# A change to a kernel

A Trainium2 kernel in raw Bass for eight cores. Each change is traced through the code before it is run; then its result is given, and at the end why.

## The inputs

From the reference program:

~~~python
D_MODEL = 1024
BATCH = 8
SEQ = 2048
DEPTH = 1
D_MIX = 2 * D_MODEL
D_A = D_MIX // 2
D_B = D_MIX - D_A
A_GROUPS = 8
A_GROUP_DIM = D_A // A_GROUPS
A_CHUNK = 128
B_HEADS = 4
B_DK = D_B // 2 // B_HEADS
B_DV = D_B // B_HEADS
B_GATE_RANK = 16
B_GATE_TAU = 16.0
B_CHUNK = 64
D_IN = 3 * D_A + 2 * B_HEADS * B_DK + 2 * D_B + B_GATE_RANK
EPS = 1e-6
def setup_inputs(seed: int = 0) -> dict:
    key = jax.random.key(seed)
    ks = jax.random.split(key, 13)
    f32 = jnp.float32
    nrm = lambda k, shp, sc: jax.random.normal(k, shp, f32) * sc
    return {
        "x": jax.random.normal(ks[0], (BATCH, SEQ, D_MODEL), f32),
        "pre_norm_g": 1.0 + nrm(ks[1], (DEPTH, D_MODEL), 0.02),
        "w_in": nrm(ks[2], (DEPTH, D_MODEL, D_IN), D_MODEL ** -0.5),
        "w_a2": nrm(ks[3], (DEPTH, B_GATE_RANK, B_HEADS * B_DK), B_GATE_RANK ** -0.5),
        "b_a2": nrm(ks[4], (DEPTH, B_HEADS * B_DK), 0.1),
        "a_ln_g": 1.0 + nrm(ks[5], (DEPTH, D_A), 0.02),
        "a_ln_b": nrm(ks[6], (DEPTH, D_A), 0.02),
        "a_w_s": nrm(ks[7], (DEPTH, A_GROUPS, A_CHUNK, A_CHUNK), A_CHUNK ** -0.5),
        "a_b_s": 1.0 + nrm(ks[8], (DEPTH, A_GROUPS, A_CHUNK), 0.02),
        "b_norm_g": 1.0 + nrm(ks[9], (DEPTH, D_B), 0.02),
        "w_out": nrm(ks[10], (DEPTH, D_MIX, D_MODEL), D_MIX ** -0.5),
        "post_norm_g": 1.0 + nrm(ks[11], (DEPTH, D_MODEL), 0.02),
    }
~~~

## The kernel

This version passes the check below. Parts that the changes do not touch are left out, as marked.

~~~python
import math
import numpy as np
import concourse.bass as bass
import concourse.mybir as mybir
from concourse.bass_utils import run_bass_kernel_spmd
F32 = mybir.dt.float32
BF16 = mybir.dt.bfloat16
AF = mybir.ActivationFunctionType
ALU = mybir.AluOpType
D = 1024
SEQ = 2048
NT = SEQ // 128
D_IN = 6160
EPS = 1e-6
C_AU, C_AV, C_AG, C_Q, C_K, C_V, C_BG, C_LR = 0, 1024, 2048, 3072, 3584, 4096, 5120, 6144
WBLOCKS = [("lr", C_LR, 16), ("v0", C_V, 512), ("q", C_Q, 512), ("k", C_K, 512), ("v1", C_V + 512, 512),
           ("bg0", C_BG, 512), ("bg1", C_BG + 512, 512), ("av0", C_AV, 512), ("av1", C_AV + 512, 512),
           ("au0", C_AU, 512), ("au1", C_AU + 512, 512), ("ag0", C_AG, 512), ("ag1", C_AG + 512, 512)]
G = 4
K_ID, K_TRIL, K_END = 0, 128, 256
def host_consts():
    c = np.zeros((128, K_END), np.float32)
    c[:, K_ID:K_ID + 128] = np.eye(128, dtype=np.float32)
    j = np.arange(128)[:, None]
    i = np.arange(128)[None, :]
    c[:, K_TRIL:K_TRIL + 128] = (j <= i).astype(np.float32)
    return c
def relayout_w_in(w):
    w3 = w.reshape(8, 128, D_IN).transpose(1, 0, 2)
    parts = [w3[:, :, c0:c0 + n].reshape(128, 8 * n) for (k, c0, n) in WBLOCKS]
    return np.ascontiguousarray(np.concatenate(parts, axis=1))
def relayout_w_out(w):
    return np.ascontiguousarray(w.reshape(16, 128, 2, 512).transpose(1, 2, 0, 3)).reshape(128, 16 * D)
NB = 6
def list_of_uses(ntiles):
    uses = []
# ... lines 37 to 40 left out
    for t in range(G):
        uses += [("bg0", t), ("bg1", t)]
        uses += [("kv0", t), ("kv1", t)]
        uses += [("boT", t - 1)] if t else []
    uses += [("av0", 0), ("av1", 0), ("au0", 0), ("boT", G - 1), ("au1", 0)]
    for t in range(1, G):
        uses += [("av0", t), ("av1", t), ("sp0", t - 1), ("sp1", t - 1), ("ag0", t - 1), ("ag1", t - 1), ("au0", t), ("au1", t)]
    uses += [("ag0", G - 1), ("ag1", G - 1), ("sp0", G - 1), ("sp1", G - 1), ("lr", G), ("v0", G), ("gl", G)]
    for t in range(G, ntiles):
        more = t + 1 < ntiles
        uses += [("v0", t)] if t > G else []
        uses += [("v1", t), ("av0", t), ("av1", t)]
        uses += [("q", t), ("k", t), ("au0", t), ("au1", t)]
        uses += [("lr", t + 1)] if more else []
        uses += [("sc", t)]
        uses += [("sp0", t), ("sp1", t), ("bg0", t), ("bg1", t)]
        uses += [("kv0", t), ("kv1", t)] if more else []
        uses += [("ag0", t), ("ag1", t)]
        uses += [("gl", t + 1)] if more else []
    return uses + [("y0", ntiles - 1), ("y1", ntiles - 1), ("boT", ntiles - 1)]
def build_nc(ntiles=NT):
    nc = bass.Bass("TRN2", target_bir_lowering=False, dynamic_dma_scratch_size=4096)
    seq = ntiles * 128
    x = nc.dram_tensor("x", [seq, D], F32, kind="ExternalInput").ap()
    pre_g = nc.dram_tensor("pre_g", [128, 8], F32, kind="ExternalInput").ap()
    w_in = nc.dram_tensor("w_in", [128, 8 * D_IN], F32, kind="ExternalInput").ap()
    w_a2 = nc.dram_tensor("w_a2", [16, 512], F32, kind="ExternalInput").ap()
    b_a2 = nc.dram_tensor("b_a2", [128, 4], F32, kind="ExternalInput").ap()
    ln_g = nc.dram_tensor("ln_g", [128, 8], F32, kind="ExternalInput").ap()
    ln_b = nc.dram_tensor("ln_b", [128, 8], F32, kind="ExternalInput").ap()
    w_s = nc.dram_tensor("w_s", [128, 1024], F32, kind="ExternalInput").ap()
    b_s = nc.dram_tensor("b_s", [1, 1024], F32, kind="ExternalInput").ap()
    bn_g = nc.dram_tensor("bn_g", [128, 8], F32, kind="ExternalInput").ap()
    w_out = nc.dram_tensor("w_out", [128, 16 * D], F32, kind="ExternalInput").ap()
    post_g = nc.dram_tensor("post_g", [1, D], F32, kind="ExternalInput").ap()
    consts = nc.dram_tensor("consts", [128, K_END], F32, kind="ExternalInput").ap()
    out = nc.dram_tensor("out", [seq, D], F32, kind="ExternalOutput").ap()
    LNS = math.log(128.0 ** -0.5)
    TAU = 1.0 / 16
# ... lines 80 to 88 left out
    Qsb = sb("Qsb", [128, 8, 128], F32)
# ... lines 90 to 92 left out
    lng = sb("lng", [128, 8], F32)
# ... lines 94 to 101 left out
    NX = 2
# ... lines 103 to 105 left out
    usg = sb("usg", [128, 2048], F32)
    uT = usg[:, 0:1024].rearrange("p (g t) -> p g t", g=8)
    sgT = usg[:, 1024:2048].rearrange("p (g t) -> p g t", g=8)
    vg = sb("vg", [128, D], F32)
    bo = sb("bo", [128, D], BF16)
    sgB = sb("sgB", [128, D], F32)
# ... lines 112 to 114 left out
    edk = sb("edk", [128, 3072], F32)
    EX = sb("EX", [128, G + 1, 4, 2], F32)
# ... lines 117 to 125 left out
    aoT = sb("aoT", [128, 8, 128], BF16)
    t2 = sb("t2", [128, D], F32)
# ... lines 128 to 130 left out
    pb = [nc.alloc_psum_tensor(f"pb{i}", [128, 512], F32) for i in range(NB)]
    po = nc.alloc_psum_tensor("po", [128, 1024], F32)
    words = lambda home, a, n: home[:, a:a + n]
    half = lambda home, a, n: home[:, a:a + n // 2].bitcast(BF16)
    X_HOME = (2048, 3072, 7168, 6144)
# ... lines 136 to 142 left out
    odd = lambda t: t < G and t % 2 == 1
# ... lines 144 to 146 left out
    groups = lambda a: a.rearrange("p (g t) -> p g t", g=8)
    boT_ = [groups(half(edk, 1024 * t, 1024)) if t < G - 1 else boT[:, :, :] for t in range(ntiles)]
    aoT_ = [groups(half(edk, 1024 * t + 512, 1024)) if t < G - 1 else aoT[:, :, :] for t in range(ntiles)]
    sgB_ = [usg[:, 1024:2048] if odd(t) else sgB[:, :] for t in range(ntiles)]
    EX_ = [EX[:, min(t, G)] for t in range(ntiles)]
    squares = (sgB[:, :], vb[:, :], flat(boT), flat(aoT))
    sq_ = [squares[t] if t < G else hb[:, :] for t in range(ntiles)]
    hb_ = [bo if t in (1, 3) else hb for t in range(ntiles)]
    vn = bo
    t1 = t2[:, :].rearrange("p (g t) -> p g t", g=8)
    wTf = xn[:, :].rearrange("p (g t) -> p g t", g=8)
    wa2f = vg[:, 0:512]
    lrf = Qsb[:, 0, 0:64].bitcast(BF16).rearrange("p (c n) -> p c n", c=8)
    bsrow = pgB[0:1, :]
    te, ve, se, ge, sy = nc.tensor, nc.vector, nc.scalar, nc.gpsimd, nc.sync
    sem = nc.alloc_semaphore
# ... lines 163 to 177 left out
    FILL = {"wa2f": 1, "w_lr": 2, "keep": 3, "keep0": 4, "ones": 5, "scT tiles": 6}
# ... lines 179 to 182 left out
    s_qe, s_ke, s_kdT, s_kd, s_sc = sem("qeT_qfT"), sem("keT"), sem("kdT"), sem("kd"), sem("scT")
# ... lines 184 to 186 left out
    s_u, s_sgB, s_sgT = sem("u_halves"), sem("sgB_halves"), sem("sgT_halves")
    s_t1, s_u1, s_ao = sem("t1_halves"), sem("u_t1"), sem("aoT")
    s_o, s_sso, s_mso, s_ro, s_bo, s_boT = sem("o_banks"), sem("sso"), sem("mso"), sem("ro"), sem("bo"), sem("boT")
    s_bo1 = sem("bo_first_half")
    s_al, s_mh, s_yh = [sem(f"aoT_last_{i}") for i in range(2)], sem("y_last_mean_half"), sem("y_last_halves")
    s_y, s_ssy, s_msy, s_ry, s_yn, s_out = sem("y_psum"), sem("ssy"), sem("msy"), sem("ry"), sem("yn"), sem("out_tile")
    uses = list_of_uses(ntiles)
    number = {u: n for n, u in enumerate(uses)}
    claimed = [0]
    def read_by(what, t):
        return {"Q": (s_Q, t + 1), "hT": (s_hT, t + 1), "lr": (s_lrx, t + 1), "gl": (s_eg, t + 1),
                "v0": (s_v[0], t + 1), "v1": (s_v[1], t + 1), "boT": (s_boT, t + 1),
                "av0": (s_vg, 2 * t + 1), "av1": (s_vg, 2 * t + 2), "q": (s_qe, t + 1), "k": (s_kdT, t + 1),
                "au0": (s_u, 2 * t + 1), "au1": (s_u, 2 * t + 2), "kdT": (s_kd, t + 1), "sc": (s_sc, t + 1),
                "sp0": (s_t1, 2 * t + 1), "sp1": (s_t1, 2 * t + 2), "bg0": (s_sgB, 2 * t + 1), "bg1": (s_sgB, 2 * t + 2),
                "kv0": (s_St, 4 * t + 2), "kv1": (s_St, 4 * t + 4), "ag0": (s_sgT, 2 * t + 1), "ag1": (s_sgT, 2 * t + 2)}[what]
    def claim(what, t):
        n = number[what, t]
        assert n == claimed[0], (what, t)
        claimed[0] += 1
        if n >= NB:
            signal, count = read_by(*uses[n - NB])
            te.wait_ge(signal, count)
        return pb[n % NB]
    def done(what, t):
        return full[number[what, t] % NB]
    def filled(engine, what, t):
        n = number[what, t]
        engine.wait_ge(full[n % NB], n // NB + 1)
        return pb[n % NB]
    def wait_x(engine, t):
        if t < G:
            engine.wait_ge(ld_x[t], 16)
        else:
            engine.wait_ge(ld_xn, 16 * (t - G + 1))
    def sp_program():
        def load_xn(t):
            if t > G:
                sy.wait_ge(s_hb, t)
            sy.dma_start(out=xn_[t], in_=x[t * 128:(t + 1) * 128, :]).then_inc(ld_x[t] if t < G else ld_xn, 16)
        def load_xr(t):
            if t >= NX:
                sy.wait_ge(st_out[t % NX], 16 * (t // NX))
            sy.dma_start(out=xr[t % NX][:, :], in_=x[t * 128:(t + 1) * 128, :]).then_inc(ld_xr[t % NX], 16)
        def store(t):
            sy.wait_ge(s_out, t + 1)
            sy.dma_start(out=out[t * 128:(t + 1) * 128, :], in_=xr[t % NX][:, :]).then_inc(st_out[t % NX], 16)
# ... lines 234 to 278 left out
    def pe_program():
        def transposed_h(t):
            ptb = claim("hT", t)[:, :].bitcast(BF16).rearrange("p (c t) -> p c t", c=8)
            te.wait_ge(s_hb, t + 1)
            for c in range(8):
                ins = te.transpose(out=ptb[:, c, :], in_=hb_[t][:, c * 128:(c + 1) * 128], identity=identb[:, :])
            ins.then_inc(done("hT", t), 1)
        def by_token(what, t):
            hT = hTs[t % G]
            if t == 0:
                te.wait_ge(ld_w[what], 16)
            pt = claim(what, t)
            for c in range(8):
                ins = te.matmul(pt[:, :], lhsT=hT[:, c, :], rhs=wi[what][:, c, :], start=(c == 0), stop=(c == 7))
            ins.then_inc(done(what, t), 1)
        def by_feature(what, t):
            hT = hTs[t % G]
            if t == 0:
                te.wait_ge(ld_w[what], 16)
            pt = claim(what, t)
            for j in range(4):
                for c in range(8):
                    ins = te.matmul(pt[:, j * 128:(j + 1) * 128], lhsT=wi[what][:, c, j * 128:(j + 1) * 128],
                                    rhs=hT[:, c, :], start=(c == 0), stop=(c == 7))
            ins.then_inc(done(what, t), 1)
        def low_rank(t):
            hT = hTs[t % G]
            te.wait_ge(s_hT, t + 1)
            if t == 0:
                te.wait_ge(s_wlr, 1)
            plr = claim("lr", t)
            for c in range(8):
                g = 32 * (c % 4)
                ins = te.matmul(plr[g:g + 32, 0:128], lhsT=wi["lr"][:, c, :], rhs=hT[:, c, :], start=(c < 4), stop=(c >= 4), skip_group_check=True,
                                tile_position=(0, g))
            ins.then_inc(done("lr", t), 1)
        def gate(t):
            pgl = claim("gl", t)
            te.wait_ge(s_lrx, t + 1)
            for h in range(4):
                ins = te.matmul(pgl[:, h * 128:(h + 1) * 128], lhsT=wa2x[:, h * 128:(h + 1) * 128], rhs=lrx[:, :], start=True, stop=True)
            ins.then_inc(done("gl", t), 1)
        def keys_and_scores(t):
            te.wait_ge(s_kdT, t + 1)
            if t < G:
                pktb = claim("kdT", t)[:, :].bitcast(BF16)
                for h in range(4):
                    ins = te.transpose(out=pktb[:, h * 128:(h + 1) * 128], in_=kdT[:, h, :], identity=identb[:, :])
                ins.then_inc(done("kdT", t), 1)
            psc = claim("sc", t)
            for h in range(4):
                te.matmul(psc[0:64, h * 128:(h + 1) * 128], lhsT=keT[:, h, 0:64], rhs=qeT_[t][:, h, :], start=True, stop=True)
            for h in range(4):
                ins = te.matmul(psc[64:128, h * 128 + 64:(h + 1) * 128], lhsT=keT[:, h, 64:128], rhs=qfT_[t][:, h, :], start=True, stop=True)
            ins.then_inc(done("sc", t), 1)
        def spatial(t):
            te.wait_ge(s_vn, t + 1)
            for i in range(2):
                pt = claim(f"sp{i}", t)
                for j in range(4):
                    g = 4 * i + j
                    ins = te.matmul(pt[:, j * 128:(j + 1) * 128], lhsT=vn[:, g * 128:(g + 1) * 128], rhs=wTb[:, g, :], start=True, stop=True)
                ins.then_inc(done(f"sp{i}", t), 1)
        def attend(t):
            te.wait_ge(s_sc, t + 1)
            if t == 0:
                te.wait_ge(s_bsB, 2)
            te.wait_ge(s_v[0], t + 1)
            te.wait_ge(s_v[1], t + 1)
            if t >= G:
                te.wait_ge(s_yn, t)
            te.wait_ge(s_Sb, t + 1)
            for h in range(4):
                hc = slice(h * 256, (h + 1) * 256)
                if 0 < t < G and h % 2 == 0:
                    te.wait_ge(s_bo if h else s_bo1, t)
                te.matmul(po[:, hc], lhsT=scT_[t][:, h, :], rhs=vb_[t][:, hc], start=(h % 2 == 0), stop=False, skip_group_check=True)
                ins = te.matmul(po[:, hc], lhsT=qeT_[t][:, h, :], rhs=Sb[:, h, :], start=False, stop=True, skip_group_check=True)
                if h % 2 == 1:
                    ins.then_inc(s_o, 1)
            if t + 1 == ntiles:
                return
            if t < G:
                te.wait_ge(s_kd, t + 1)
            else:
                te.wait_ge(ld_kd, 16 * (t - G + 1))
            for i in range(2):
                pkv = claim(f"kv{i}", t)
                for h in (2 * i, 2 * i + 1):
                    ins = te.matmul(pkv[:, (h % 2) * 256:(h % 2 + 1) * 256], lhsT=kd_[t][:, h * 128:(h + 1) * 128],
                                    rhs=vb_[t][:, h * 256:(h + 1) * 256], start=True, stop=True)
                ins.then_inc(done(f"kv{i}", t), 1)
        def transposed_bo(t):
            pbtb = claim("boT", t)[:, :].bitcast(BF16).rearrange("p (c t) -> p c t", c=8)
            te.wait_ge(s_bo, t + 1)
            for c in range(8):
                ins = te.transpose(out=pbtb[:, c, :], in_=bo[:, c * 128:(c + 1) * 128], identity=identb[:, :])
            ins.then_inc(done("boT", t), 1)
        def output(t):
            if 0 < t < G:
                te.wait_ge(s_yn, t)
            if t >= G:
                te.wait_ge(s_bo, t + 1)
            te.wait_ge(s_ao, t + 1)
            for hh in range(2):
                if t == 0:
                    te.wait_ge(ld_wo[hh], 16)
                for fc in range(16):
                    if hh == 0 and fc == 8:
                        te.wait_ge(s_boT, max(t + 1, G))
                    lh = aoT_[t][:, fc, :] if fc < 8 else boT_[t][:, fc - 8, :]
                    ins = te.matmul(po[:, hh * 512:(hh + 1) * 512], lhsT=lh, rhs=wo[:, hh, fc, :], start=(fc == 0), stop=(fc == 15))
            ins.then_inc(s_y, 1)
# ... lines 392 to 405 left out
        def constant_part(i):
            if i == 0:
                te.wait_ge(s_wTf, 1)
            pt = claim("Q", i)
            for j in range(4):
                g = 4 * i + j
                ins = te.matmul(pt[:, j * 128:(j + 1) * 128], lhsT=ones[:, :], rhs=wTf[:, g, :], start=True, stop=True)
            ins.then_inc(done("Q", i), 1)
# ... lines 414 to 418 left out
        for hh in range(2):
# ... lines 420 to 455 left out
        transposed_bo(G - 1)
        by_feature("au1", 0)
        for t in range(1, G):
            by_token("av0", t)
            by_token("av1", t)
            spatial(t - 1)
            by_feature("ag0", t - 1)
            by_feature("ag1", t - 1)
            by_feature("au0", t)
            by_feature("au1", t)
        by_feature("ag0", G - 1)
        by_feature("ag1", G - 1)
        spatial(G - 1)
        low_rank(G)
        by_token("v0", G)
        gate(G)
        output(0)
        for t in range(G, ntiles):
# ... lines 474 to 483 left out
            if t == G:
                output(2)
            by_feature("au1", t)
            if more:
                low_rank(t + 1)
            keys_and_scores(t)
            if t == G:
                output(3)
            spatial(t)
            by_token("bg0", t)
            by_token("bg1", t)
            attend(t)
            by_feature("ag0", t)
            by_feature("ag1", t)
            if more:
                gate(t + 1)
        last_output(ntiles - 1)
    def act_program():
        def square_x(t):
            wait_x(se, t)
            se.activation(out=sq_[t], in_=xn_[t], func=AF.Square, accum_out=stx[:, t % 4, 0:1]).then_inc(s_ssx, 1)
        def copy_lr(t):
            plr = filled(se, "lr", t)
            se.copy(out=lrx[:, :], in_=plr[:, 0:128]).then_inc(s_lrx, 1)
        def log_decay(t):
            pgl = filled(se, "gl", t)
            for h in range(4):
                ins = se.activation(out=cs_[t][:, h, :], in_=pgl[:, h * 128:(h + 1) * 128], func=AF.Exp, scale=-1.0, bias=nba2[:, h:h + 1])
            ins.then_inc(s_eg, 1)
            se.wait_ge(s_eg, t + 1)
            se.activation(out=flat(cs_[t]), in_=flat(cs_[t]), func=AF.Ln, bias=1.0).then_inc(s_sp, 1)
        def decays_q(t):
            se.wait_ge(s_dc, t + 1)
            if 2 <= t < G:
                se.wait_ge(s_qe, t - 1)
            se.activation(out=Eq_[t], in_=dc_[t][:, :, 0:192], func=AF.Exp, scale=-TAU, bias=lns_t[:, 0:1]).then_inc(s_Eq, 1)
        def decays_k(t):
            if 2 <= t < G:
                se.wait_ge(s_kdT, t - 1)
            se.activation(out=Ek_[t], in_=dc_[t][:, :, 64:320], func=AF.Exp, scale=TAU).then_inc(s_Ek, 1)
            if t > G:
                se.wait_ge(s_St, 4 * t)
            se.activation(out=EX_[t], in_=cs_[t][:, :, 31::96], func=AF.Exp, scale=-TAU).then_inc(s_EX, 1)
        def copy_kd(t):
            pktb = filled(se, "kdT", t)[:, :].bitcast(BF16)
            se.copy(out=kd_[t], in_=pktb[:, 0:512]).then_inc(s_kd, 1)
        def copy_v(hh, t):
            pt = filled(se, f"v{hh}", t)
            se.copy(out=vb_[t][:, hh * 512:(hh + 1) * 512], in_=pt[:, :]).then_inc(s_v[hh], 1)
        def gelu_v(t):
            for hh in range(2):
                pt = filled(se, f"av{hh}", t)
                if hh == 0 and t > 0:
                    se.wait_ge(s_vn, t)
                se.activation(out=vg[:, hh * 512:(hh + 1) * 512], in_=pt[:, :], func=AF.Gelu).then_inc(s_vg, 1)
        def gelu_u(t):
            for hh in range(2):
                pt = filled(se, f"au{hh}", t)
                if hh == 0 and t > 0:
                    se.wait_ge(s_ao, t)
                se.activation(out=uT[:, hh * 4:(hh + 1) * 4, :].rearrange("p g t -> p (g t)"), in_=pt[:, :], func=AF.Gelu).then_inc(s_u, 1)
        def silu_b(t):
            for hh in range(2):
                pt = filled(se, f"bg{hh}", t)
                if hh == 0 and t > 1:
                    se.wait_ge(s_bo, t - 1 if t < G else t)
                if hh == 0 and t == G:
                    se.wait_ge(s_kdT, t + 1)
                se.activation(out=sgB_[t][:, hh * 512:(hh + 1) * 512], in_=pt[:, :], func=AF.Silu).then_inc(s_sgB, 1)
        def square_o(t):
            for h in range(4):
                if h % 2 == 0:
                    se.wait_ge(s_o, 2 * t + h // 2 + 1)
                ins = se.activation(out=(t2 if t < G else bo)[:, h * 256:(h + 1) * 256], in_=po[:, h * 256:(h + 1) * 256], func=AF.Square, accum_out=stat[:, 16 + h:17 + h])
            ins.then_inc(s_sso, 1)
        def silu_a(t):
            for hh in range(2):
                pt = filled(se, f"ag{hh}", t)
                se.activation(out=sgT[:, hh * 4:(hh + 1) * 4, :].rearrange("p g t -> p (g t)"), in_=pt[:, :], func=AF.Silu).then_inc(s_sgT, 1)
        def square_y(t):
            se.wait_ge(s_y, t + 1)
            if t < G:
                se.wait_ge(s_u1, G)
                if t > 0:
                    se.wait_ge(s_out, t)
            se.activation(out=t2[:, :], in_=po[:, :], func=AF.Square, accum_out=stat[:, 32:33]).then_inc(s_ssy, 1)
        se.dma_start(out=cst[:, :], in_=consts[:, :]).then_inc(ld_cst, 16)
        se.dma_start(out=gt[:, :], in_=pre_g[:, :]).then_inc(ld_gt, 16)
        se.dma_start(out=nba2[:, :], in_=b_a2[:, :]).then_inc(ld_ba2, 16)
# ... lines 573 to 576 left out
        se.activation(out=stat[:, 39:40], in_=mhalf[:, 0:1], func=AF.Exp)
# ... lines 578 to 582 left out
        for hh in range(2):
            se.copy(out=flat(Qsb)[:, hh * 512:(hh + 1) * 512], in_=po[:, hh * 512:(hh + 1) * 512]).then_inc(s_bsB, 1)
        square_x(2)
        square_x(3)
# ... lines 587 to 610 left out
        copy_v(1, 1)
        copy_kd(2)
        copy_v(1, 2)
        copy_kd(3)
        copy_v(1, 3)
        for t in range(G):
            silu_b(t)
            square_o(t)
        gelu_v(0)
        gelu_u(0)
        for t in range(1, G):
            gelu_v(t)
            silu_a(t - 1)
            gelu_u(t)
            if t == 1:
                square_x(G)
        silu_a(G - 1)
        copy_lr(G)
        copy_v(0, G)
        log_decay(G)
        square_y(0)
        for t in range(G, ntiles):
            more = t + 1 < ntiles
            if t > G:
                copy_v(0, t)
            copy_v(1, t)
            if t == G:
                gelu_v(t)
                square_y(1)
            if more:
                square_x(t + 1)
            decays_q(t)
            decays_k(t)
            if t > G:
                gelu_v(t)
                square_y(t - 1)
            if t == G:
                square_y(2)
            gelu_u(t)
            if more:
                copy_lr(t + 1)
            if t == G:
                square_y(3)
            silu_b(t)
            square_o(t)
            silu_a(t)
            if more:
                log_decay(t + 1)
        for hh in range(2):
            pt = filled(se, f"y{hh}", ntiles - 1)
            se.activation(out=t2[:, hh * 512:(hh + 1) * 512], in_=pt[:, :], func=AF.Square, accum_out=stat[:, 32 + 3 * hh:33 + 3 * hh]).then_inc(s_ssy, 1)
    def dve_program():
        def mean_x(t):
            ve.wait_ge(s_ssx, t + 1)
            ve.tensor_scalar(out=stx[:, t % 4, 1:2], in0=stx[:, t % 4, 0:1], scalar1=1.0 / D, scalar2=EPS, op0=ALU.mult, op1=ALU.add).then_inc(s_msx, 1)
        def scale_x(t):
            ve.wait_ge(s_rx, t + 1)
            ve.tensor_scalar(out=hb_[t][:, :], in0=xn_[t], scalar1=stx[:, t % 4, 2:3], scalar2=None, op0=ALU.mult).then_inc(s_hb, 1)
        def take_hT(t):
            if t < G:
                ptb = filled(ve, "hT", t)[:, :].bitcast(BF16).rearrange("p (c t) -> p c t", c=8)
            else:
                ve.wait_ge(ld_hT, 16 * (t - G + 1))
                ptb = hTs[t % G][:, :, :]
            ve.tensor_tensor(out=hTs[t % G][:, :, :], in0=ptb, in1=gt[:, :].unsqueeze(2).to_broadcast([128, 8, 128]), op=ALU.mult).then_inc(s_hT, 1)
        def sum_decays(t):
            ve.wait_ge(s_sp, t + 1)
            ve.tensor_tensor_scan(out=flat(cs_[t]), data0=flat(keep), data1=flat(cs_[t]), initial=0.0,
                                  op0=ALU.mult, op1=ALU.add).then_inc(s_cs, 1)
        def take_q(t):
            pq = filled(ve, "q", t)
            ve.wait_ge(s_Eq, t + 1)
            ve.tensor_tensor(out=qeT_[t].rearrange("p h (b t) -> p h b t", b=2), in0=pq[:, :].rearrange("p (h b t) -> p h b t", h=4, b=2),
                             in1=Eq_[t][:, :, 0:128].rearrange("p h (b t) -> p h b t", b=2)[:, :, ::-1, :], op=ALU.mult)
            ve.tensor_tensor(out=qfT_[t], in0=pq[:, :].rearrange("p (h t) -> p h t", h=4)[:, :, 64:128], in1=Eq_[t][:, :, 128:192], op=ALU.mult).then_inc(s_qe, 1)
        def take_k(t):
            pk3 = filled(ve, "k", t)[:, :].rearrange("p (h t) -> p h t", h=4)
            ve.wait_ge(s_Ek, t + 1)
            ve.tensor_tensor(out=keT[:, :, :], in0=pk3, in1=Ek_[t][:, :, 0:128], op=ALU.mult).then_inc(s_ke, 1)
            ve.tensor_tensor(out=kdT[:, :, :], in0=pk3, in1=Ek_[t][:, :, 128:256], op=ALU.mult).then_inc(s_kdT, 1)
        def take_scores(t):
            psc = filled(ve, "sc", t)[:, :].rearrange("p (h t) -> p h t", h=4)
            ve.tensor_tensor(out=scT_[t][0:64, :, :], in0=psc[0:64, :, :], in1=cst[0:64, K_TRIL:K_TRIL + 128].unsqueeze(1).to_broadcast([64, 4, 128]), op=ALU.mult)
            ve.tensor_tensor(out=scT_[t][64:128, :, 64:128], in0=psc[64:128, :, 64:128],
                             in1=cst[64:128, K_TRIL + 64:K_TRIL + 128].unsqueeze(1).to_broadcast([64, 4, 64]), op=ALU.mult).then_inc(s_sc, 1)
        def update_state(t):
            if t > 0:
                ve.wait_ge(s_St, 4 * t)
            ve.wait_ge(s_Sb, t + 1)
            for h in range(4):
                pkv = filled(ve, f"kv{h // 2}", t)
                ve.scalar_tensor_tensor(out=St[:, h, :], in0=St[:, h, :], scalar=EX_[t][:, h, 1:2], in1=pkv[:, (h % 2) * 256:(h % 2 + 1) * 256],
                                        op0=ALU.mult, op1=ALU.add).then_inc(s_St, 1)
        def last_a_half():
            ve.wait_ge(s_u1, ntiles)
            ve.wait_ge(s_sgT, 2 * ntiles - 1)
            ve.tensor_tensor(out=aoT_[ntiles - 1][:, 0:4, :], in0=uT[:, 0:4, :], in1=sgT[:, 0:4, :], op=ALU.mult).then_inc(s_al[0], 1)
        def mean_o(t):
            ve.wait_ge(s_sso, t + 1)
            ve.tensor_scalar(out=stat[:, 20:24], in0=stat[:, 16:20], scalar1=1.0 / 256, scalar2=EPS, op0=ALU.mult, op1=ALU.add).then_inc(s_mso, 1)
        def normed_o(t):
            ve.wait_ge(s_ro, t + 1)
            ve.wait_ge(s_sgB, 2 * t + 2)
            for h in range(4):
                ins = ve.scalar_tensor_tensor(out=bo[:, h * 256:(h + 1) * 256], in0=po[:, h * 256:(h + 1) * 256], scalar=stat[:, 24 + h:25 + h],
                                              in1=sgB_[t][:, h * 256:(h + 1) * 256], op0=ALU.mult, op1=ALU.mult)
                if h == 1:
                    ins.then_inc(s_bo1, 1)
            ins.then_inc(s_bo, 1)
        def take_Q(i):
            pt = filled(ve, "Q", i)
            for j in range(4):
                g = 4 * i + j
                ins = ve.scalar_tensor_tensor(out=Qsb[:, g, :], in0=pt[:, j * 128:(j + 1) * 128], scalar=lnb[:, g:g + 1], in1=Qsb[:, g, :],
                                              op0=ALU.mult, op1=ALU.add)
            ins.then_inc(s_Q, 1)
        def take_boT(t):
            if G <= t < ntiles - 1:
                ve.wait_ge(ld_boT, 16 * (t - G + 1))
                pbtb = boT_[t]
            else:
                pbtb = filled(ve, "boT", t)[:, :].bitcast(BF16).rearrange("p (c t) -> p c t", c=8)
            ve.tensor_tensor(out=boT_[t], in0=pbtb, in1=bng[:, :].unsqueeze(2).to_broadcast([128, 8, 128]), op=ALU.mult).then_inc(s_boT, 1)
        def stats_v(t):
            ve.wait_ge(s_vg, 2 * t + 1)
            ve.bn_stats(out=bnst[:, 0:6], in_=vg[:, 0:512])
            ve.wait_ge(s_vg, 2 * t + 2)
            ve.bn_stats(out=bnst[:, 6:12], in_=vg[:, 512:1024]).then_inc(s_bns, 1)
            ve.wait_ge(s_bns, t + 1)
            ve.bn_aggr(out=stat[:, 8:10], in_=bnst[:, :]).then_inc(s_mv, 1)
            ve.wait_ge(s_mv, t + 1)
            ve.tensor_scalar(out=stat[:, 10:11], in0=stat[:, 9:10], scalar1=EPS, scalar2=None, op0=ALU.add).then_inc(s_lve, 1)
            ve.wait_ge(s_lr, t + 1)
            ve.tensor_scalar(out=vn[:, :], in0=vg[:, :], scalar1=stat[:, 8:9], scalar2=stat[:, 11:12], op0=ALU.subtract, op1=ALU.mult).then_inc(s_vn, 1)
        def gate_sum(t, outs):
            if outs > 0:
                ve.wait_ge(s_out, outs)
            if 0 < t <= G:
                ve.wait_ge(s_u1, t)
            for i in range(2):
                pt = filled(ve, f"sp{i}", t)
                for j in range(4):
                    g = 4 * i + j
                    ins = ve.scalar_tensor_tensor(out=t1[:, g, :], in0=pt[:, j * 128:(j + 1) * 128], scalar=lng[:, g:g + 1], in1=Qsb[:, g, :],
                                                  op0=ALU.mult, op1=ALU.add)
                ins.then_inc(s_t1, 1)
        def mean_y(t):
            ve.wait_ge(s_ssy, t + 1)
            ve.tensor_scalar(out=stat[:, 33:34], in0=stat[:, 32:33], scalar1=1.0 / D, scalar2=EPS, op0=ALU.mult, op1=ALU.add).then_inc(s_msy, 1)
        def normed_y(t):
            ve.wait_ge(s_ry, t + 1)
            ve.scalar_tensor_tensor(out=t2[:, :], in0=po[:, :], scalar=stat[:, 34:35], in1=pgB[:, :], op0=ALU.mult, op1=ALU.mult).then_inc(s_yn, 1)
        ve.memset(wa2f, 0.0).then_inc(s_fill, 1)
        ve.memset(wi["lr"][:, :, 16:32], 0.0).then_inc(s_fill, 1)
# ... lines 765 to 770 left out
        ve.tensor_copy(out=identb[:, :], in_=cst[:, K_ID:K_ID + 128]).then_inc(s_ident, 1)
# ... lines 772 to 775 left out
        ve.tensor_copy(out=wi["lr"][:, :, 0:16], in_=lrf).then_inc(s_wlr, 1)
# ... lines 777 to 781 left out
        ve.tensor_copy(out=wa2x[:, :], in_=wa2f).then_inc(s_wa2, 1)
        take_hT(1)
        ve.wait_ge(ld_ba2, 16)
        ve.tensor_scalar(out=nba2[:, :], in0=nba2[:, :], scalar1=-1.0, scalar2=None, op0=ALU.mult).then_inc(s_nba2, 1)
        mean_x(2)
        scale_x(2)
# ... lines 788 to 821 left out
        for t in range(1, G):
            gate_sum(t - 1, 0)
            stats_v(t)
            if t == 2:
                mean_x(G)
                scale_x(G)
                take_hT(G)
        gate_sum(G - 1, 0)
        sum_decays(G)
        ve.wait_ge(ld_pgB, 16)
        mean_y(0)
        normed_y(0)
        for t in range(G, ntiles):
            more = t + 1 < ntiles
            if t > G:
                sum_decays(t)
            if t == G:
                stats_v(t)
                mean_y(1)
                normed_y(1)
            if more:
                mean_x(t + 1)
            if t > G:
                take_boT(t - 1)
            if more:
                scale_x(t + 1)
            if t > G:
                stats_v(t)
            if more:
                take_hT(t + 1)
            take_q(t)
            take_k(t)
            if t == G:
                mean_y(2)
                normed_y(2)
                take_scores(t)
                mean_y(3)
                normed_y(3)
            else:
                mean_y(t - 1)
                normed_y(t - 1)
                take_scores(t)
            gate_sum(t, t)
            if more:
                update_state(t)
            mean_o(t)
            if not more:
                last_a_half()
            normed_o(t)
        t = ntiles - 1
        take_boT(t)
        ve.wait_ge(s_ssy, t + 1)
        ve.tensor_scalar(out=stat[:, 36:37], in0=stat[:, 32:33], scalar1=1.0 / D, scalar2=EPS, op0=ALU.mult, op1=ALU.add).then_inc(s_mh, 1)
        ve.wait_ge(s_mh, 1)
        ve.wait_ge(s_ssy, t + 2)
        ve.tensor_scalar(out=stat[:, 33:34], in0=stat[:, 35:36], scalar1=1.0 / D, scalar2=stat[:, 36:37], op0=ALU.mult, op1=ALU.add).then_inc(s_msy, 1)
        ve.wait_ge(s_ry, t + 1)
        for hh in range(2):
            hc = slice(hh * 512, (hh + 1) * 512)
            pt = pb[number[f"y{hh}", t] % NB]
            ve.scalar_tensor_tensor(out=t2[:, hc], in0=pt[:, :], scalar=stat[:, 34:35], in1=pgB[:, hc], op0=ALU.mult, op1=ALU.mult).then_inc(s_yn, 1)
        ve.wait_ge(s_yn, t + 2)
        ve.wait_ge(ld_xr[t % NX], 16 * (t // NX + 1))
        ve.tensor_tensor(out=xr[t % NX][:, 512:1024], in0=xr[t % NX][:, 512:1024], in1=t2[:, 512:1024], op=ALU.add).then_inc(s_yh, 1)
    def pool_program():
        def load_weights(keys):
            for (k, c0, n) in WBLOCKS:
                if k == "lr" and k in keys:
                    ge.dma_start(out=lrf.rearrange("p c n -> p (c n)"), in_=w_in[:, 8 * offset[k]:8 * (offset[k] + n)]).then_inc(ld_w[k], 16)
                elif k in keys:
                    ge.dma_start(out=wi[k][:, :, :].rearrange("p c n -> p (c n)"), in_=w_in[:, 8 * offset[k]:8 * (offset[k] + n)],
                                 max_dma_last_dim=8192).then_inc(ld_w[k], 16)
        def load_x(t):
            ge.dma_start(out=xn_[t], in_=x[t * 128:(t + 1) * 128, :]).then_inc(ld_x[t], 16)
        def root_x(t):
            ge.wait_ge(s_msx, t + 1)
            ge.tensor_tensor(out=stx[:, t % 4, 2:3], in0=stx[:, t % 4, 1:2], in1=mhalf[:, 0:1], op=ALU.pow).then_inc(s_rx, 1)
        def decay_differences(t):
            ge.wait_ge(s_cs, t + 1)
            if t == G:
                ge.wait_ge(s_y, 2)
            if t > G:
                ge.wait_ge(s_Ek, t)
            elif 2 <= t < G:
                ge.wait_ge(s_Ek, t - 1)
            for (c0, a, b, ref) in ((0, 64, 128, 31), (64, 0, 64, 31), (128, 64, 128, 95), (192, 0, 128, 127)):
                ins = ge.tensor_tensor(out=dc_[t][:, :, c0:c0 + b - a], in0=cs_[t][:, :, a:b], in1=cs_[t][:, :, ref:ref + 1].to_broadcast([128, 4, b - a]), op=ALU.subtract)
            ins.then_inc(s_dc, 1)
        def scaled_state(t):
            ge.wait_ge(s_EX, t + 1)
            if t > 0:
                ge.wait_ge(s_o, 2 * t)
            for h in range(4):
                if t > 0:
                    ge.wait_ge(s_St, 4 * (t - 1) + h + 1)
                ins = ge.tensor_scalar(out=Sb[:, h, :], in0=St[:, h, :], scalar1=EX_[t][:, h, 0:1], scalar2=1.0, op0=ALU.mult, op1=ALU.mult)
            ins.then_inc(s_Sb, 1)
        def root_v(t):
            ge.wait_ge(s_lve, t + 1)
            ge.tensor_tensor(out=stat[:, 11:12], in0=stat[:, 10:11], in1=mhalf[:, 0:1], op=ALU.pow).then_inc(s_lr, 1)
        def root_o(t):
            ge.wait_ge(s_mso, t + 1)
            ge.tensor_tensor(out=stat[:, 24:28], in0=stat[:, 20:24], in1=mhalf[:, 0:4], op=ALU.pow).then_inc(s_ro, 1)
        def gated_u(t):
            ge.wait_ge(s_u, 2 * t + 2)
            ge.wait_ge(s_t1, 2 * t + 2)
            ge.tensor_tensor(out=uT[:, :, :], in0=uT[:, :, :], in1=t1, op=ALU.mult).then_inc(s_u1, 1)
        def gated_a(t):
            ge.wait_ge(s_u1, t + 1)
            ge.wait_ge(s_sgT, 2 * t + 2)
            ge.tensor_tensor(out=aoT_[t], in0=uT[:, :, :], in1=sgT[:, :, :], op=ALU.mult).then_inc(s_ao, 1)
        def root_y(t):
            ge.wait_ge(s_msy, t + 1)
            ge.tensor_tensor(out=stat[:, 34:35], in0=stat[:, 33:34], in1=mhalf[:, 0:1], op=ALU.pow).then_inc(s_ry, 1)
        def add_y(t):
            ge.wait_ge(s_yn, t + 1)
            ge.wait_ge(ld_xr[t % NX], 16 * (t // NX + 1))
            ge.tensor_tensor(out=xr[t % NX][:, :], in0=xr[t % NX][:, :], in1=t2[:, :], op=ALU.add).then_inc(s_out, 1)
        offset, columns = {}, 0
        for (k, c0, n) in WBLOCKS:
# ... lines 942 to 969 left out
        ge.tensor_tensor(out=wTb[:, :, :], in0=wTf[:, :, :], in1=tril, op=ALU.mult)
        ge.tensor_tensor(out=wTf[:, :, :], in0=wTf[:, :, :], in1=tril, op=ALU.mult).then_inc(s_wTf, 1)
        scaled_state(0)
        for t in range(G):
# ... lines 974 to 977 left out
        for hh in range(2):
            ge.dma_start(out=wo[:, hh, :, :].rearrange("p c n -> p (c n)"), in_=w_out[:, hh * 8192:(hh + 1) * 8192], max_dma_last_dim=8192).then_inc(ld_wo[hh], 16)
        root_v(0)
        for t in range(1, G):
            gated_u(t - 1)
            root_v(t)
            gated_a(t - 1)
            if t == 2:
                root_x(G)
        gated_u(G - 1)
        gated_a(G - 1)
        root_y(0)
        add_y(0)
        for t in range(G, ntiles):
            if t == G:
                root_v(t)
                root_y(1)
            decay_differences(t)
            if t == G:
                add_y(1)
            if t + 1 < ntiles:
                root_x(t + 1)
            scaled_state(t)
            if t == G:
                root_y(2)
                add_y(2)
            else:
                root_v(t)
            root_y(t - 1)
            add_y(t - 1)
            gated_u(t)
            root_o(t)
            if t + 1 < ntiles:
                gated_a(t)
        t = ntiles - 1
        ge.wait_ge(s_u1, t + 1)
        ge.wait_ge(s_sgT, 2 * t + 2)
        ge.tensor_tensor(out=aoT_[t][:, 4:8, :], in0=uT[:, 4:8, :], in1=sgT[:, 4:8, :], op=ALU.mult).then_inc(s_al[1], 1)
        root_y(t)
        ge.wait_ge(s_yn, t + 1)
        ge.wait_ge(ld_xr[t % NX], 16 * (t // NX + 1))
        ge.tensor_tensor(out=xr[t % NX][:, 0:512], in0=xr[t % NX][:, 0:512], in1=t2[:, 0:512], op=ALU.add).then_inc(s_out, 1)
    sp_program()
    pe_program()
# ... lines 1022 to 1025 left out
_CACHE = {}
def kernel(x, pre_norm_g, w_in, w_a2, b_a2, a_ln_g, a_ln_b, a_w_s, a_b_s, b_norm_g, w_out, post_norm_g):
# ... lines 1028 to 1030 left out
    B = x.shape[0]
# ... lines 1032 to 1043 left out
~~~

## The check

Each version is built for the chip and then run in the instruction-level simulator with its race detector on. The run must end, and the outputs must be finite and agree with the reference within bounds. A version can fail by a data race, a semaphore race, a deadlock, NaN or inf, wrong values, a read of memory that it has not written, or a refusal by the build. The simulator fills memory that was never written with NaN and refuses most reads of bytes that still belong to an earlier tile.

## Change 1, to the kernel above

~~~diff
--- before.py
+++ after.py
@@ -44,7 +44,7 @@
         uses += [("boT", t - 1)] if t else []
     uses += [("av0", 0), ("av1", 0), ("au0", 0), ("boT", G - 1), ("au1", 0)]
     for t in range(1, G):
-        uses += [("av0", t), ("av1", t), ("sp0", t - 1), ("sp1", t - 1), ("ag0", t - 1), ("ag1", t - 1), ("au0", t), ("au1", t)]
+        uses += [("av0", t), ("av1", t), ("sp0", t - 1), ("sp1", t - 1), ("au0", t), ("au1", t), ("ag0", t - 1), ("ag1", t - 1)]
     uses += [("ag0", G - 1), ("ag1", G - 1), ("sp0", G - 1), ("sp1", G - 1), ("lr", G), ("v0", G), ("gl", G)]
     for t in range(G, ntiles):
         more = t + 1 < ntiles
@@ -52,10 +52,11 @@
         uses += [("v1", t), ("av0", t), ("av1", t)]
         uses += [("q", t), ("k", t), ("au0", t), ("au1", t)]
         uses += [("lr", t + 1)] if more else []
-        uses += [("sc", t)]
-        uses += [("sp0", t), ("sp1", t), ("bg0", t), ("bg1", t)]
+        uses += [("sc", t), ("sp0", t), ("sp1", t), ("bg0", t), ("bg1", t)]
+        uses += [("ag0", t)] if t == G else []
         uses += [("kv0", t), ("kv1", t)] if more else []
-        uses += [("ag0", t), ("ag1", t)]
+        uses += [("ag0", t)] if t > G else []
+        uses += [("ag1", t)]
         uses += [("gl", t + 1)] if more else []
     return uses + [("y0", ntiles - 1), ("y1", ntiles - 1), ("boT", ntiles - 1)]
 def build_nc(ntiles=NT):
@@ -152,8 +153,9 @@
     squares = (sgB[:, :], vb[:, :], flat(boT), flat(aoT))
     sq_ = [squares[t] if t < G else hb[:, :] for t in range(ntiles)]
     hb_ = [bo if t in (1, 3) else hb for t in range(ntiles)]
+    uT_ = [groups(sgB[:, :]) if odd(t) else uT for t in range(ntiles)]
     vn = bo
-    t1 = t2[:, :].rearrange("p (g t) -> p g t", g=8)
+    t1_ = [groups(edk[:, 2048:3072] if t == G else t2[:, :]) for t in range(ntiles)]
     wTf = xn[:, :].rearrange("p (g t) -> p g t", g=8)
     wa2f = vg[:, 0:512]
     lrf = Qsb[:, 0, 0:64].bitcast(BF16).rearrange("p (c n) -> p c n", c=8)
@@ -459,10 +461,10 @@
             by_token("av0", t)
             by_token("av1", t)
             spatial(t - 1)
+            by_feature("au0", t)
+            by_feature("au1", t)
             by_feature("ag0", t - 1)
             by_feature("ag1", t - 1)
-            by_feature("au0", t)
-            by_feature("au1", t)
         by_feature("ag0", G - 1)
         by_feature("ag1", G - 1)
         spatial(G - 1)
@@ -487,13 +489,16 @@
             if more:
                 low_rank(t + 1)
             keys_and_scores(t)
-            if t == G:
-                output(3)
             spatial(t)
             by_token("bg0", t)
+            if t == G:
+                output(3)
             by_token("bg1", t)
+            if t == G:
+                by_feature("ag0", t)
             attend(t)
-            by_feature("ag0", t)
+            if t > G:
+                by_feature("ag0", t)
             by_feature("ag1", t)
             if more:
                 gate(t + 1)
@@ -520,6 +525,8 @@
         def decays_k(t):
             if 2 <= t < G:
                 se.wait_ge(s_kdT, t - 1)
+            if t == G + 1:
+                se.wait_ge(s_u1, t)
             se.activation(out=Ek_[t], in_=dc_[t][:, :, 64:320], func=AF.Exp, scale=TAU).then_inc(s_Ek, 1)
             if t > G:
                 se.wait_ge(s_St, 4 * t)
@@ -539,27 +546,27 @@
         def gelu_u(t):
             for hh in range(2):
                 pt = filled(se, f"au{hh}", t)
-                if hh == 0 and t > 0:
-                    se.wait_ge(s_ao, t)
-                se.activation(out=uT[:, hh * 4:(hh + 1) * 4, :].rearrange("p g t -> p (g t)"), in_=pt[:, :], func=AF.Gelu).then_inc(s_u, 1)
-        def silu_b(t):
-            for hh in range(2):
-                pt = filled(se, f"bg{hh}", t)
-                if hh == 0 and t > 1:
-                    se.wait_ge(s_bo, t - 1 if t < G else t)
-                if hh == 0 and t == G:
-                    se.wait_ge(s_kdT, t + 1)
-                se.activation(out=sgB_[t][:, hh * 512:(hh + 1) * 512], in_=pt[:, :], func=AF.Silu).then_inc(s_sgB, 1)
+                if hh == 0 and t == 1:
+                    se.wait_ge(s_bo, G)
+                elif hh == 0 and t > 1:
+                    se.wait_ge(s_ao, t - 1 if t < G else t)
+                se.activation(out=uT_[t][:, hh * 4:(hh + 1) * 4, :].rearrange("p g t -> p (g t)"), in_=pt[:, :], func=AF.Gelu).then_inc(s_u, 1)
+        def silu_b(t, hh):
+            pt = filled(se, f"bg{hh}", t)
+            if hh == 0 and t > 1:
+                se.wait_ge(s_bo, t - 1 if t < G else t)
+            if hh == 0 and t == G:
+                se.wait_ge(s_kdT, t + 1)
+            se.activation(out=sgB_[t][:, hh * 512:(hh + 1) * 512], in_=pt[:, :], func=AF.Silu).then_inc(s_sgB, 1)
         def square_o(t):
             for h in range(4):
                 if h % 2 == 0:
                     se.wait_ge(s_o, 2 * t + h // 2 + 1)
                 ins = se.activation(out=(t2 if t < G else bo)[:, h * 256:(h + 1) * 256], in_=po[:, h * 256:(h + 1) * 256], func=AF.Square, accum_out=stat[:, 16 + h:17 + h])
             ins.then_inc(s_sso, 1)
-        def silu_a(t):
-            for hh in range(2):
-                pt = filled(se, f"ag{hh}", t)
-                se.activation(out=sgT[:, hh * 4:(hh + 1) * 4, :].rearrange("p g t -> p (g t)"), in_=pt[:, :], func=AF.Silu).then_inc(s_sgT, 1)
+        def silu_a(t, hh):
+            pt = filled(se, f"ag{hh}", t)
+            se.activation(out=sgT[:, hh * 4:(hh + 1) * 4, :].rearrange("p g t -> p (g t)"), in_=pt[:, :], func=AF.Silu).then_inc(s_sgT, 1)
         def square_y(t):
             se.wait_ge(s_y, t + 1)
             if t < G:
@@ -614,17 +621,20 @@
         copy_kd(3)
         copy_v(1, 3)
         for t in range(G):
-            silu_b(t)
+            silu_b(t, 0)
+            silu_b(t, 1)
             square_o(t)
         gelu_v(0)
         gelu_u(0)
         for t in range(1, G):
             gelu_v(t)
-            silu_a(t - 1)
             gelu_u(t)
             if t == 1:
                 square_x(G)
-        silu_a(G - 1)
+            silu_a(t - 1, 0)
+            silu_a(t - 1, 1)
+        silu_a(G - 1, 0)
+        silu_a(G - 1, 1)
         copy_lr(G)
         copy_v(0, G)
         log_decay(G)
@@ -636,9 +646,10 @@
             copy_v(1, t)
             if t == G:
                 gelu_v(t)
-                square_y(1)
             if more:
                 square_x(t + 1)
+            if t == G:
+                square_y(1)
             decays_q(t)
             decays_k(t)
             if t > G:
@@ -649,11 +660,16 @@
             gelu_u(t)
             if more:
                 copy_lr(t + 1)
+            silu_b(t, 0)
             if t == G:
                 square_y(3)
-            silu_b(t)
+            silu_b(t, 1)
+            if t == G:
+                silu_a(t, 0)
             square_o(t)
-            silu_a(t)
+            if t > G:
+                silu_a(t, 0)
+            silu_a(t, 1)
             if more:
                 log_decay(t + 1)
         for hh in range(2):
@@ -745,13 +761,15 @@
         def gate_sum(t, outs):
             if outs > 0:
                 ve.wait_ge(s_out, outs)
-            if 0 < t <= G:
+            if t == G:
+                ve.wait_ge(s_y, 3)
+            elif 0 < t < G:
                 ve.wait_ge(s_u1, t)
             for i in range(2):
                 pt = filled(ve, f"sp{i}", t)
                 for j in range(4):
                     g = 4 * i + j
-                    ins = ve.scalar_tensor_tensor(out=t1[:, g, :], in0=pt[:, j * 128:(j + 1) * 128], scalar=lng[:, g:g + 1], in1=Qsb[:, g, :],
+                    ins = ve.scalar_tensor_tensor(out=t1_[t][:, g, :], in0=pt[:, j * 128:(j + 1) * 128], scalar=lng[:, g:g + 1], in1=Qsb[:, g, :],
                                                   op0=ALU.mult, op1=ALU.add)
                 ins.then_inc(s_t1, 1)
         def mean_y(t):
@@ -825,6 +843,7 @@
             if t == 2:
                 mean_x(G)
                 scale_x(G)
+            if t == 3:
                 take_hT(G)
         gate_sum(G - 1, 0)
         sum_decays(G)
@@ -836,32 +855,35 @@
             if t > G:
                 sum_decays(t)
             if t == G:
+                mean_x(t + 1)
                 stats_v(t)
+                scale_x(t + 1)
                 mean_y(1)
                 normed_y(1)
-            if more:
-                mean_x(t + 1)
-            if t > G:
-                take_boT(t - 1)
-            if more:
-                scale_x(t + 1)
-            if t > G:
-                stats_v(t)
-            if more:
+                take_q(t)
+                take_k(t)
                 take_hT(t + 1)
-            take_q(t)
-            take_k(t)
-            if t == G:
                 mean_y(2)
                 normed_y(2)
                 take_scores(t)
+                gate_sum(t, 0)
                 mean_y(3)
                 normed_y(3)
             else:
+                if more:
+                    mean_x(t + 1)
+                take_boT(t - 1)
+                if more:
+                    scale_x(t + 1)
+                stats_v(t)
+                if more:
+                    take_hT(t + 1)
+                take_q(t)
+                take_k(t)
                 mean_y(t - 1)
                 normed_y(t - 1)
                 take_scores(t)
-            gate_sum(t, t)
+                gate_sum(t, t)
             if more:
                 update_state(t)
             mean_o(t)
@@ -925,11 +947,11 @@
         def gated_u(t):
             ge.wait_ge(s_u, 2 * t + 2)
             ge.wait_ge(s_t1, 2 * t + 2)
-            ge.tensor_tensor(out=uT[:, :, :], in0=uT[:, :, :], in1=t1, op=ALU.mult).then_inc(s_u1, 1)
+            ge.tensor_tensor(out=uT_[t], in0=uT_[t], in1=t1_[t], op=ALU.mult).then_inc(s_u1, 1)
         def gated_a(t):
             ge.wait_ge(s_u1, t + 1)
             ge.wait_ge(s_sgT, 2 * t + 2)
-            ge.tensor_tensor(out=aoT_[t], in0=uT[:, :, :], in1=sgT[:, :, :], op=ALU.mult).then_inc(s_ao, 1)
+            ge.tensor_tensor(out=aoT_[t], in0=uT_[t], in1=sgT[:, :, :], op=ALU.mult).then_inc(s_ao, 1)
         def root_y(t):
             ge.wait_ge(s_msy, t + 1)
             ge.tensor_tensor(out=stat[:, 34:35], in0=stat[:, 33:34], in1=mhalf[:, 0:1], op=ALU.pow).then_inc(s_ry, 1)
@@ -981,31 +1003,35 @@
         for t in range(1, G):
             gated_u(t - 1)
             root_v(t)
-            gated_a(t - 1)
             if t == 2:
                 root_x(G)
+            gated_a(t - 1)
         gated_u(G - 1)
         gated_a(G - 1)
         root_y(0)
         add_y(0)
         for t in range(G, ntiles):
             if t == G:
+                root_x(t + 1)
                 root_v(t)
                 root_y(1)
             decay_differences(t)
             if t == G:
                 add_y(1)
-            if t + 1 < ntiles:
-                root_x(t + 1)
-            scaled_state(t)
-            if t == G:
+                scaled_state(t)
                 root_y(2)
                 add_y(2)
+                gated_u(t)
+                root_y(3)
+                add_y(3)
             else:
+                if t + 1 < ntiles:
+                    root_x(t + 1)
+                scaled_state(t)
                 root_v(t)
-            root_y(t - 1)
-            add_y(t - 1)
-            gated_u(t)
+                root_y(t - 1)
+                add_y(t - 1)
+                gated_u(t)
             root_o(t)
             if t + 1 < ntiles:
                 gated_a(t)
~~~

### Trace

1. Hunks in order.
- `list_of_uses`: for t in 1..3, `au0/au1(t)` move before `ag0/ag1(t-1)`; at t == G, `ag0` moves before `kv0/kv1`.
- `uT_`: tiles 1 and 3 keep u in `sgB`. `t1_`: tile G keeps t1 in `edk[:, 2048:3072]`, the others in `t2`.
- PE: the same two reorders; `output(3)` goes between `bg0` and `bg1` of tile G.
- ACT: `decays_k(G+1)` gains a wait on `s_u1`; `gelu_u` writes `uT_[t]` with other waits; `silu_b` and `silu_a` are split by half; `silu_a(t-1)` moves after `gelu_u(t)`; `square_x(G+1)` and `square_y(1)` swap.
- DVE: `gate_sum(G)` waits for `s_y` 3 instead of `s_u1`, and for no `s_out`; `take_hT(G)` moves to t == 3; the tile G body is reordered.
- Pool: `gated_u` and `gated_a` use `uT_`, `t1_`; `root_x(G)` goes before `gated_a(1)`; the tile G body is reordered.

2. Claim order. `claim` asserts `n == claimed[0]`. For t = 1 the list reads av0, av1, sp0(0), sp1(0), au0, au1, ag0(0), ag1(0), and PE calls in that order. At t = 4 the list gives sc, sp0, sp1, bg0, bg1, ag0, kv0, kv1, ag1, gl(5); PE gives `keys_and_scores`, `spatial`, bg0, `output(3)` (which claims nothing), bg1, ag0, `attend`, ag1, `gate(5)`. For t > 4, ag0 follows kv1 in both; at the last tile kv is absent from both. The assertion holds.

3. Can the six banks deadlock in the loop t = 1..3? Count from av0(0) = 0: au0(0) = 2, boT(3) = 3, au1(0) = 4, av0(1) = 5, av1(1) = 6, sp0(0) = 7, sp1(0) = 8, au0(1) = 9, au1(1) = 10, ag0(0) = 11, ag1(0) = 12, av0(2) = 13. au0(1) needs `s_boT` 4; au1(1) needs `s_u` 2; ag0(0) and ag1(0) need `s_vg` 3 and 4; av0(2) needs `s_t1` 1. All come from work earlier on their queues. au0(2) = 17 needs ag0(0) read, `s_sgT` 1, which ACT gives at the end of trip t = 1. No cycle appears.

4. `uT_[1]` in `sgB`. Tiles 0 and 2 keep silu(bg) there, last read by `normed_o(2)`. `gelu_u(1)` has `se.wait_ge(s_bo, G)`, so all four `normed_o` have finished. Does `gelu_u(3)` overwrite u of tile 1 too early? It waits `s_ao` 2, the end of `gated_a(1)`. `gelu_u(2)` reuses `uT` and waits `s_ao` 1, the end of `gated_a(0)`. `gelu_u(4)` waits `s_ao` 4. The homes of u are safe, and `silu_b(4, 0)` on `sgB` follows `gelu_u(4)` on ACT, after that wait.

5. `sgT` remains one buffer, `usg[:, 1024:2048]`, for every tile. `silu_a(k)` must therefore follow `gated_a(k-1)`, that is `s_ao >= k`. `silu_a` itself has only `filled(se, f"ag{hh}", t)`, so the ordering has to come from an earlier ACT wait.
- Before the change, `gelu_u(k)` with `s_ao >= k` stood ahead of `silu_a(k)`.
- Now trip t runs `gelu_u(t)`, with `s_ao >= t-1`, then `silu_a(t-1)`. At t = 2, `s_ao` 1 covers `silu_a(1)`. At t = 3, `s_ao` 2 covers `silu_a(2)`.
- After the loop `silu_a(3, 0)` needs `s_ao` 3. The last `s_ao` wait on ACT is the 2 in `gelu_u(3)`, and between `silu_a(2, 1)` and `silu_a(3, 0)` there is no other line.

6. Does the PE side close it? `silu_a(3, 0)` waits for ag0(3). With av0(3) = 0, the order is av1 1, sp0(2) 2, sp1(2) 3, au0 4, au1 5, ag0(2) 6, ag1(2) 7, ag0(3) 8, ag1(3) 9. ag0(3) claims the bank of sp0(2), `s_t1` 5; ag1(3) claims that of sp1(2), `s_t1` 6. Those counts come from `gate_sum(2)` on DVE, which waits `s_u1` 2. Neither reaches `gated_a(2)`. `by_feature` adds no other wait at t = 3.

7. The reader is `gated_a(2)`: `ge.wait_ge(s_sgT, 2 * t + 2)` is 6, the completion of `silu_a(2, 1)`. It then reads all of `sgT`. The next ACT instruction, `silu_a(3, 0)`, writes `sgT[:, 0:4]` with no wait on Pool; `silu_a(3, 1)` writes the other half. The architecture page of the Trainium skill says engines run in parallel and synchronize only through semaphores. Thus the read and the write start from the same event, the end of `silu_a(2, 1)`, with nothing between them. Could ag0(3) be late enough in practice? That would be timing; no semaphore path orders it. If PE is ahead, tile 2 is also multiplied by tile 3's gate.

8. Tile G: `silu_a(4, 0)` follows `gelu_u(4)` with `s_ao` 4, so it is covered. For t > 4 `gelu_u(t)` waits `s_ao` t, as needed.

9. `t1_[4]` in `edk[:, 2048:3072]`: the words hold boT and aoT of tile 2 (`1024 * t` with t = 2). `gate_sum(4)` waits `s_y` 3, so `output(2)` has finished reading. `output(2)` is issued before au1(4), ahead of `spatial(4)`, so that wait can be met. The next listed user, `decays_k(5)`, waits `s_u1` 5, the end of `gated_u(4)`. The homes of `dc_`, `Eq_` and `Ek_` are left out and cannot be checked further.

10. Tile G order on Pool and DVE: `root_x(5)` needs `mean_x(5)`, first on DVE, which needs `square_x(5)`; ACT runs that before `square_y(1)`. `root_v(4)` answers `stats_v(4)`. `gated_u(4)` needs `gate_sum(4)`, which precedes `mean_y(3)`; `root_y(3)` follows on Pool. `output(3)` needs `s_yn` 3 from `normed_y(2)`. `square_y(3)` follows `silu_b(4, 0)`, whose bg0 is issued before `output(3)`. No cycle is visible.

11. `t2` is still safe: `gate_sum(5, 5)` waits `s_out` 5, and `square_y(4)` needs output(4), hence `s_ao` 5, which Pool issues after `add_y(3)`. `take_hT(G)` depends on a load whose wait is in the left-out part of `sp_program`.

12. Weighing: no assertion failure and no cycle was found, and the moved u and t1 buffers close. The certain fault is on `sgT`: `gelu_u(3)` now waits for one fewer `s_ao`, leaving `silu_a(3)` unordered with `gated_a(2)`. This is met before the tile G part, on every schedule, since no semaphore orders the pair. The forecast is a data race.

Verdict before the run: it fails with a data race (chance of passing: 4 in 100).

### Result

The version failed with a data race.

~~~text
RaceCondition: Single-core race (core 0)
WRITE(usg) without proper synchronization with prior op READ(usg) which is Pool instruction #79, but this WRITE is only synchronized with Pool instructions through #76.
Prior Instruction I-7820 :  PL TensorTensor out=[dt.bfloat16@edk_set+5120:[[6144, 128], [1, 1024]]] in=[dt.float32@usg_set:[[2048, 128], [1, 1024]], dt.float32@usg_set+1024:[[2048, 128], [1, 1024]]] op=AluOpType.mult  update:S[aoT]++1
Current Instruction I-6050 : ACT Activation out=[dt.float32@usg_set+1024:[[2048, 128], [1, 512]]] in=[dt.float32@pb2_set:[[512, 128], [1, 512]], 0, 1, 0] func=ActivationFunctionType.Silu  update:S[sgT_halves]++1
~~~

## Trying a fix

Steps 5 and 7 found this. Pool #79 is `gated_a(2)`: its output at bf16 element 5120 is word 2560, `aoT_[2]`. The ACT write of `usg_set+1024` is `silu_a(3, 0)`, synchronized only through #76, `gated_a(1)`. It needs `s_ao` 3.

~~~diff
--- before.py
+++ after.py
@@ -567,4 +567,6 @@
         def silu_a(t, hh):
             pt = filled(se, f"ag{hh}", t)
+            if hh == 0 and t == G - 1:
+                se.wait_ge(s_ao, t)
             se.activation(out=sgT[:, hh * 4:(hh + 1) * 4, :].rearrange("p g t -> p (g t)"), in_=pt[:, :], func=AF.Silu).then_inc(s_sgT, 1)
         def square_y(t):
~~~

The wait puts both halves of `silu_a(3)` after `gated_a(2)`. That instruction needs `s_sgT` 6, `s_t1` 6 and `root_v(3)`, all fed by ACT work ahead of the wait, so no cycle forms. Other `sgT` writes are covered by `gelu_u`. `uT_[3]` in `sgB` is released before `decays_k(4)` by `square_y(1)`, through `s_out` 1. The risk is a second fault over buffer homes or loads in left-out lines. Chance of passing: 80 in 100.

The patched version passed the check.

The pass confirms the cause and a cure in the simulator; the patched version was not run on a chip. The rest of the change stays. The added wait holds `silu_a(3, 0)`, and the ACT work queued behind it, until `gated_a(2)` has finished. No other printed `sgT` write needs the wait. The release of `uT_[3]` before `decays_k(4)` follows from the printed waits; whether `decays_k(4)` writes in `sgB` at all rests on left-out lines.

## Why change 1 failed

The deciding rule comes from the Trainium skill's architecture page: engines synchronize only through semaphores. Before the change `gelu_u(3)` waited for `s_ao` 3 ahead of `silu_a(3)` on ACT, and that one wait protected both `uT` and `sgT`. Tile 3's u got another home and the wait was relaxed for it, while `sgT` kept its single home. A chip could multiply tile 2 by tile 3's gate (not run).

The trace in hindsight. The forecast of a data race was right, and steps 5 to 7 decided it.

Step 9 left the homes of `dc_`, `Eq_` and `Ek_` open, step 11 rested on a load wait in left-out lines, and step 3 on the left-out lines around `take_boT(3)`. The patched version, which adds only the `s_ao` wait, passed, so none of these failed in the simulator. The trace named no second fault.

To carry over. When a buffer moves and a wait is relaxed for it, list every other buffer that this wait ordered on the same engine, such as `sgT` behind the `s_ao` wait in `gelu_u`, and recount the last trip and the first line after the loop.
